# A change to a kernel

A Trainium2 kernel in Tile for eight cores. Each change is traced through the code before it is run; then its result is given, and at the end why.

## The inputs

From the reference program:

~~~python
D_MODEL = 1024
BATCH = 1
SEQ = 128
DEPTH = 1
DEC_BATCH = 1
DEC_SEQ = 1024
PAST_LEN = 128
GRID_W = 64
POOL_GROUPS = 4
POOL_GROUP_DIM = D_MODEL // 8
POOL_DIM = POOL_GROUPS * POOL_GROUP_DIM
POOL_WINDOWS = (2, 4, 8, 16)
DN_HEADS = 8
DN_HEAD_DIM = D_MODEL // DN_HEADS
DN_DIM = DN_HEADS * DN_HEAD_DIM
CONV_K = 5
CHUNK = 64
N_BRANCH = 2
N_EXPERTS = 16
EXPERT_DIM = D_MODEL
EC_FACTOR = 2
EPS = 1e-6
OFF_POOL = 0
OFF_Q = OFF_POOL + POOL_DIM
OFF_K = OFF_Q + DN_DIM
OFF_V = OFF_K + DN_DIM
OFF_G = OFF_V + DN_DIM
OFF_BETA = OFF_G + DN_DIM
OFF_ALPHA = OFF_BETA + 2 * DN_HEADS
OFF_MERGE = OFF_ALPHA + 2 * DN_HEADS
IN_COLS = OFF_MERGE + N_BRANCH * D_MODEL
kernel_name = "hybrid_pool_deltanet_ec_diffusion_step"
~~~

The reference program's inputs, by name, type and shape, before any split over the cores:

~~~text
x_prompt: bfloat16 [1, 128, 1024]
x_sample: bfloat16 [1, 1024, 1024]
state_dn_fwd: bfloat16 [1, 1, 8, 128, 128]
state_dn_bwd: bfloat16 [1, 1, 8, 128, 128]
c: bfloat16 [1, 1024]
c_ctx: bfloat16 [1024]
ada_w: bfloat16 [1, 1024, 6144]
ada_b: bfloat16 [1, 6144]
norm1_g: bfloat16 [1, 1024]
norm2_g: bfloat16 [1, 1024]
w_in: bfloat16 [1, 1024, 6688]
pool_w: bfloat16 [1, 4, 128, 128]
pool_scale: bfloat16 [1, 512]
pool_proj: bfloat16 [1, 512, 1024]
dn_conv: bfloat16 [1, 5, 3072]
dn_a_log: bfloat16 [1, 2, 8]
dn_dt_bias: bfloat16 [1, 2, 8]
dn_onorm_g: bfloat16 [1, 128]
dn_proj: bfloat16 [1, 1024, 1024]
w_out: bfloat16 [1, 1024, 1024]
router_w: bfloat16 [1, 1024, 16]
exp_w_gate: bfloat16 [1, 16, 1024, 1024]
exp_w_up: bfloat16 [1, 16, 1024, 1024]
exp_w_down: bfloat16 [1, 16, 1024, 1024]
final_norm_g: bfloat16 [1024]
~~~

## The kernel

This version passes the check below. Parts that the changes do not touch are left out, as marked.

~~~python
import numpy as np
from concourse import mybir, bass
F32 = mybir.dt.float32
F16 = mybir.dt.float16
BF = mybir.dt.bfloat16
ACT = mybir.ActivationFunctionType
OP = mybir.AluOpType
AX = mybir.AxisListType
ALL = [list(range(8))]
EIGHT = ("core_a", "core_b", "hbm")
DBG = False
WIN = (2, 4, 8, 16)
def input_shard_spec():
    return {
        "exp_w_gate": (None, EIGHT, None, None),
        "exp_w_up": (None, EIGHT, None, None),
        "exp_w_down": (None, EIGHT, None, None),
    }
def _win(L, w):
    t = np.arange(L)
    lo = np.clip(t - w // 2, 0, L)
    hi = np.clip(t + w // 2, 0, L)
    m = np.zeros((L, L), np.float64)
    for i in range(L):
        m[i, lo[i]:hi[i]] = 1.0 / (hi[i] - lo[i])
    return m
def _consts():
    P = 128
# ... lines 29 to 42 left out
    c16["iota"] = np.tile(r[None, :], (P, 1)).astype(float)
# ... lines 44 to 51 left out
    def cat(c, dt):
        off, o = {}, 0
        for n in c:
            off[n] = o
            o += c[n].shape[1]
        return np.concatenate([c[n] for n in c], 1).astype(dt), off
# ... lines 58 to 66 left out
def kernel(tc, ins, outs):
    nc = tc.nc
    V, S, G, PE = nc.vector, nc.scalar, nc.gpsimd, nc.tensor
# ... lines 70 to 74 left out
    def dbg(name, ap):
        if not DBG:
            return
        t = nc.dram_tensor("dbg_" + name, list(ap.shape), ap.dtype)
        nc.sync.dma_start(out=t[:], in_=ap)
    pid = nc.partition_id()
    def coll(shared, sends):
        with tc.collective(replica_groups=ALL, shared_outs=[o for o, _, _ in sends], sems=1) as cc:
            (recv,) = cc.sems
            n = 0
            for o, i, kw in sends:
                n += cc.remote_dma_broadcast_einops(o, i, remote_sem=recv, **kw)
            cc.wait_inc(recv, n, acquire=[o for o, _, _ in sends])
    def coll_rs(out, in_, pat):
        with tc.collective(replica_groups=ALL, shared_outs=[out], shared_ins=[in_], sems=1) as cc:
            (recv,) = cc.sems
            n = cc.remote_dma_broadcast_einops(out, in_, remote_sem=recv, reduce=pat, op=OP.add)
            cc.wait_inc(recv, n, acquire=[out], acquire_for_writing=[in_])
    import contextlib
    with contextlib.ExitStack() as es:
        pers = es.enter_context(tc.tile_pool(name="pers", bufs=1))
        es.enter_context(tc.manual_schedule())
        psum = es.enter_context(tc.tile_pool(name="psum", bufs=8, space=bass.MemoryType.PSUM))
        def ps(cols=512, dt=F32, p=128):
            return psum.tile([p, cols], dt, name="ps", tag="ps")
        def T(pool, shape, dt, name, tag=None):
            return pool.tile(list(shape), dt, name=name, tag=tag or name)
        flip = [0]
        def evac(out, in_):
            flip[0] ^= 1
            if flip[0]:
                V.tensor_copy(out, in_)
            else:
                S.activation(out, in_, ACT.Copy)
        def r3(ap, n, f=128):
            return ap[:, 0:n * f].rearrange("p (j f) -> p j f", f=f)
        C16 = T(pers, a16.shape, F16, "C16")
        C32 = T(pers, a32.shape, F32, "C32")
        def c16(n):
            return C16[:, off16[n]:off16[n] + 128]
        def c32(n):
            return C32[:, off32[n]:off32[n] + 128]
        id16, id32, ones32, iota, ones16 = c16("ident"), c32("ident"), c32("ones"), c16("iota"), c16("ones")
        iotap = C32[:, off32["iotap"]:off32["iotap"] + 1]
        def cstart(sends):
            cm = tc.collective(replica_groups=ALL, shared_outs=[o for o, _, _ in sends], sems=1)
            cc = cm.__enter__()
            (recv,) = cc.sems
            n = 0
            for o, i, kw in sends:
                n += cc.remote_dma_broadcast_einops(o, i, remote_sem=recv, **kw)
            return cm, cc, recv, n, [o for o, _, _ in sends]
        def cwait(h):
            cm, cc, recv, n, o = h
            cc.wait_inc(recv, n, acquire=o)
            cm.__exit__(None, None, None)
        def cmulti(outs_, n):
            cm = tc.collective(replica_groups=ALL, shared_outs=outs_, sems=n)
            return cm, cm.__enter__()
        def csend(hm, i, sends):
            hm_cm, cc = hm
            return i, sum(cc.remote_dma_broadcast_einops(o, a_, remote_sem=cc.sems[i], **kw) for o, a_, kw in sends), [o for o, _, _ in sends]
        def cget(hm, w):
            i, n, o = w
            hm[1].wait_inc(hm[1].sems[i], n, acquire=o)
        def after(loads, h):
            for ld in loads:
                tc.add_manual_dep(ld.ins, h[1].last_trigger.ins.name, mybir.DependencyInfo(mybir.DependencyClass.Sync, mybir.DependencyReason.DATA), reason="send first")
        neghalf = T(pers, [128, 160], F32, "neghalf")
        V.memset(neghalf[:], -0.5)
        def rsqrt(out, in_, p=128):
            n = in_.shape[-1]
            G.tensor_tensor(out=out, in0=in_, in1=neghalf[0:p, 0:n], op=OP.pow)
# ... lines 148 to 153 left out
        recvP = T(pers, [64, 8, 144], F16, "recvP")
# ... lines 155 to 160 left out
        LB = T(pers, [128, 2, 16], F32, "LB")
        gF = T(pers, [128, 1024], BF, "gF")
        stS = T(pers, [128, 2, 128], BF, "stS")
        wp = es.enter_context(tc.tile_pool(name="wp", bufs=1))
        Wmh_ = T(wp, [128, 9, 1024], BF, "Wmh", tag="s2")
        Wdn_ = T(wp, [128, 9, 1024], BF, "Wdn", tag="s3")
        Wmh, Wdn = Wmh_[:, 0:8, :], Wdn_[:, 0:8, :]
        win = ins["w_in"][0].rearrange("(k p) f -> p k f", p=128)
        es2 = es.enter_context(contextlib.ExitStack())
        with tc.tile_pool(name="sh", bufs=1, side="right") as sh, contextlib.ExitStack() as fs:
            fl = contextlib.ExitStack()
            lp = fl.enter_context(tc.tile_pool(name="lp", bufs=1, side="left"))
            fa = contextlib.ExitStack()
            fr = fa.enter_context(tc.tile_pool(name="front", bufs=1, side="left"))
            xst = fa.enter_context(tc.tile_pool(name="xst", bufs=2, side="left"))
# ... lines 176 to 179 left out
            def rowload(q, r, lo, n, ap):
                q.dma_start(out=r[lo:lo + n, :], in_=ap.rearrange("(a b) -> a b", b=128))
            def xtile(t):
                xt = xst.tile([128, 1024], BF, name="xt", tag="xt", bufs=9)
                dma(out=xt[:], in_=ins["x_sample"][0, 128 * t:128 * t + 128, :] if t < 8 else ins["x_prompt"][0])
                return xt
            def halfload(dst, src):
                return [dma(out=dst[:, 0:8, 512 * q:512 * q + 512], in_=src[:, :, 512 * q:512 * q + 512]) for q in range(2)]
            W = {}
            def wload(pool, nm, e, tag=None, slots=8, h=None, cols_=None):
                if cols_:
                    w = T(pool, [128, cols_], BF, nm + str(e), tag)
                    W[nm, e] = w[:, 0:8192].rearrange("p (k f) -> p k f", k=8)
                else:
                    w = T(pool, [128, slots, 1024], BF, nm + str(e), tag)
                    W[nm, e] = w[:, 0:8, :]
                ld = halfload(W[nm, e], ins["exp_w_" + nm][0, e].rearrange("(k p) f -> p k f", p=128))
                if h is not None:
                    after(ld, h)
# ... lines 199 to 245 left out
            def lateload():
                Wpp = T(wp, [128, 4, 1024], BF, "Wpp", tag="s4")
                Wml = T(wp, [128, 8320], BF, "Wml", tag="s1")[:, 0:8192].rearrange("p (k f) -> p k f", k=8)
                halfload(Wml, win[:, :, 4640:5664])
                dma(out=Wpp[:], in_=ins["pool_proj"][0].rearrange("(k p) f -> p k f", p=128))
                return Wpp, Wml
            def warm(n):
                p = ps()
                for _ in range(n):
                    PE.matmul(p[:, 0:128], lhsT=id16, rhs=id16, start=True, stop=True)
# ... lines 256 to 267 left out
            def ada(w, nm, c0, g0):
                pm = ps()
                for m in range(nm):
                    for k in range(8):
                        PE.matmul(pm[:, 2 * m:2 * m + 2], lhsT=w[:, k, 128 * m:128 * m + 128], rhs=cnd[:, k, :], start=(k == 0), stop=(k == 7))
                mine = T(sh, [128, 2 * nm], F32, "mine%d" % g0)
                V.tensor_tensor(out=mine[:].rearrange("p (m a) -> p m a", a=2), in0=pm[:, 0:2 * nm].rearrange("p (m a) -> p m a", a=2),
                                in1=cols[:, c0:c0 + nm].unsqueeze(2).to_broadcast([128, nm, 2]), op=OP.add)
                return [(mod[:, g0:g0 + 8 * nm, :].rearrange("p (r m) a -> p r (m a)", r=8), mine[:], dict(repeat="R p f -> S p R f"))]
# ... lines 277 to 283 left out
            def sq(t):
                if t in (1, 5, 7):
                    jk = xst.tile([128, 1024], F16, name="jky", tag="jky", bufs=1)
                    V.scalar_tensor_tensor(out=jk[:], in0=xts[t][:], scalar=1.0, in1=xts[t][:], op0=OP.mult, op1=OP.mult, accum_out=ssx[:, t:t + 1])
                else:
                    jk = xst.tile([128, 1024], F16, name="jkx", tag="jkx", bufs=1)
                    S.activation(jk[:], xts[t][:], ACT.Square, accum_out=ssx[:, t:t + 1])
            def rs(lo, n):
                V.tensor_scalar(out=ssx[:, lo:lo + n], in0=ssx[:, lo:lo + n], scalar1=1.0 / 1024, scalar2=1e-6, op0=OP.mult, op1=OP.add)
                rsqrt(rx[:, lo:lo + n], ssx[:, lo:lo + n])
            def xn(t):
                xns[t] = xst.tile([128, 1024], F16, name="xn", tag="xn", bufs=5)
                V.tensor_scalar(out=xns[t][:], in0=xts[t][:], scalar1=rx[:, t:t + 1], scalar2=None, op0=OP.mult)
            def tp4(t0):
                bs = [ps(1024, F16) for _ in range(4)]
                for t in range(4):
                    for k in range(8):
                        o = 512 * (k % 2) + 128 * t
                        PE.transpose(bs[k // 2][:, o:o + 128], xns[t0 + t][:, 128 * k:128 * k + 128], id16)
                tps[t0] = bs
            def mod4(t0):
                for k in range(8):
                    o, i = h1[:, k, 128 * t0:128 * t0 + 512], tps[t0][k // 2][:, 512 * (k % 2):512 * (k % 2) + 512]
                    if k in (0, 1, 4, 5):
                        V.tensor_scalar(out=o, in0=i, scalar1=A1[:, k, 0:1], scalar2=mod[:, k, 0:1], op0=OP.mult, op1=OP.add)
                    else:
                        S.activation(o, i, ACT.Identity, scale=A1[:, k, 0:1], bias=mod[:, k, 0:1])
            def tp8():
                tps[8] = [ps(1024, F16), ps(1024, F16)]
                for k in range(8):
                    PE.transpose(tps[8][k % 2][:, 128 * k:128 * k + 128], xns[8][:, 128 * k:128 * k + 128], id16)
            def mod8():
                for k in range(8):
                    o, i = h1[:, k, 1024:1152], tps[8][k % 2][:, 128 * k:128 * k + 128]
                    if k % 2:
                        S.activation(o, i, ACT.Identity, scale=A1[:, k, 1:2], bias=mod[:, k, 1:2])
                    else:
                        V.tensor_scalar(out=o, in0=i, scalar1=A1[:, k, 1:2], scalar2=mod[:, k, 1:2], op0=OP.mult, op1=OP.add)
            pqs, pgs = {}, {}
            def projq(m, lo, n):
                p = pqs[m, lo] = ps()
                for k in range(8):
                    PE.matmul(p[:, 0:n], lhsT=Wq[:, k, m, :], rhs=h1[:, k, lo:lo + n], start=(k == 0), stop=(k == 7))
            def evq(m, lo, n, eng):
                o = 2 + lo if lo < 1024 else 1030
                if eng is S:
                    S.activation(prj[:, m, o:o + n], pqs[m, lo][:, 0:n], ACT.Copy)
                else:
                    V.tensor_copy(prj[:, m, o:o + n], pqs[m, lo][:, 0:n])
            def projg(t, nt):
                p = ps()
                for j in range(nt):
                    for k in range(8):
                        PE.matmul(p[:, 196 * j:196 * j + 196], lhsT=h1[:, k, 128 * (t + j):128 * (t + j) + 128], rhs=Wg[:, k, :], start=(k == 0), stop=(k == 7))
                pgs[t] = p[:, 0:196 * nt].rearrange("p (j f) -> p j f", f=196), nt
            def evg(t):
                pv, nt = pgs[t]
                S.activation(sgo[:, t:t + nt, :], pv[:, :, 0:128], ACT.Silu)
                V.tensor_copy(ab[:, t:t + nt, :], pv[:, :, 128:132])
                V.tensor_copy(u[:, t:t + nt, :], pv[:, :, 132:196])
# ... lines 344 to 349 left out
            sc = T(sh, [128, 3, 18], F16, "sc")
            qkt = T(lp, [128, 4, 9, 128], F16, "qkt")
            qn, kn, knT, qnT = qkt[:, 0], qkt[:, 1], qkt[:, 2], qkt[:, 3]
            X, XT = {}, {}
            def m3(b):
                return c16("m%d" % b).unsqueeze(1).to_broadcast([128, 3, 128])
            cps = {}
            def conv(t):
                base = 128 * t if t < 8 else 1028
                p = ps()
                for m in (1, 0, 2):
                    for j in range(5):
                        PE.matmul(p[:, 128 * m:128 * m + 128], lhsT=prj[:, m, base + j:base + j + 128], rhs=dg[:, 5 * m + j, :], start=(j == 0), stop=(j == 4))
                cps[t] = p
            def csilu(t):
                S.activation(qkv[:, t, :], cps[t][:, 0:384], ACT.Silu)
            def nrm(t):
                for m in range(2):
                    jk = lp.tile([128, 128], F16, name="jks", tag="jks", bufs=2)
                    q = qkv[:, t, 128 * m:128 * m + 128]
                    V.scalar_tensor_tensor(out=jk[:], in0=q, scalar=(128.0 if m == 0 else 1.0), in1=q, op0=OP.mult, op1=OP.mult, accum_out=ssq[:, t, m:m + 1])
            def bcf(ap):
                return ap.unsqueeze(2).to_broadcast([128, ap.shape[1], 128])
            rq16 = T(sh, [128, 9, 2], F16, "rq16")
            def nrm2(t0):
                sl = slice(t0, t0 + 3)
                V.tensor_tensor(out=ssq[:, sl, :], in0=ssq[:, sl, :], in1=epsT[:], op=OP.add)
                G.tensor_tensor(out=rq16[:, sl, :].rearrange("p t m -> p (t m)"), in0=ssq[:, sl, :].rearrange("p t m -> p (t m)"), in1=neghalf[:, 0:6], op=OP.pow)
            def nrm3(t0):
                sl = slice(t0, t0 + 3)
                V.tensor_tensor(out=kn[:, sl, :], in0=qkv[:, sl, 128:256], in1=bcf(rq16[:, sl, 1]), op=OP.mult)
                V.tensor_tensor(out=qn[:, sl, :], in0=qkv[:, sl, 0:128], in1=bcf(rq16[:, sl, 0]), op=OP.mult)
            kps = {}
            def ktr(t0):
                p = kps[t0] = ps(1024, F16)
                for j in range(3):
                    PE.transpose(p[:, 128 * j:128 * j + 128], kn[:, t0 + j, :], id16)
                    PE.transpose(p[:, 384 + 128 * j:512 + 128 * j], qn[:, t0 + j, :], id16)
                V.tensor_copy(qkt[:, 2:4, t0:t0 + 3, :], p[:, 0:768].rearrange("p (m j f) -> p m j f", m=2, f=128))
            def kkm(t0):
                pk = ps()
                pq = ps()
                for j in range(3):
                    t = t0 + j
                    PE.matmul(pk[:, 128 * j:128 * j + 128], lhsT=knT[:, t, :], rhs=knT[:, t, :], start=True, stop=True)
                    PE.matmul(pq[:, 128 * j:128 * j + 128], lhsT=knT[:, t, :], rhs=qnT[:, t, :], start=True, stop=True)
                kps[t0] = pk, pq
            def scl(t0):
                sl = slice(t0, t0 + 3)
                for d in range(2):
                    xl = slice(9 * d + t0, 9 * d + t0 + 3)
                    V.scalar_tensor_tensor(out=sc[:, 0, xl], in0=eg[:, xl], scalar=-1.0, in1=rq16[:, sl, 1], op0=OP.mult, op1=OP.mult)
                    V.tensor_tensor(out=sc[:, 1, xl], in0=kd[:, xl], in1=rq16[:, sl, 1], op=OP.mult)
                    V.tensor_tensor(out=sc[:, 2, xl], in0=eg[:, xl], in1=rq16[:, sl, 0], op=OP.mult)
                for d in range(2):
                    xl = slice(9 * d + t0, 9 * d + t0 + 3)
                    for n, (o, lo) in enumerate(((KW, 128), (kdec, 128), (qdec, 0))):
                        G.tensor_tensor(out=o[:, xl, :], in0=qkv[:, sl, lo:lo + 128], in1=bcf(sc[:, n, xl]), op=OP.mult)
            def mats(t0):
                pk, pq = kps[t0]
                pkb = iv.tile([128, 3, 128], F16, name="pkb", tag="pkb", bufs=2)
                pq16 = iv.tile([128, 3, 128], F16, name="pq16", tag="pq16", bufs=2)
                for j in range(3):
                    x = 9 + t0 + j
                    S.activation(pkb[:, j, :], pk[:, 128 * j:128 * j + 128], ACT.Copy, scale=nbeta[:, x:x + 1])
                S.activation(pq16[:], r3(pq, 3), ACT.Copy)
                kps[t0] = pk, pkb, pq16
            def matsd(t0):
                pk, pkb, pq16 = kps[t0]
                for j in range(3):
                    x = t0 + j
                    V.scalar_tensor_tensor(out=NLT[:, x, :], in0=dTs[t0][:, j, :], scalar=nbeta[:, x:x + 1], in1=pk[:, 128 * j:128 * j + 128], op0=OP.mult, op1=OP.mult)
                V.tensor_tensor(out=NLT[:, 9 + t0:12 + t0, :], in0=dTs[9 + t0][:], in1=pkb[:], op=OP.mult)
                for d in range(2):
                    x0 = 9 * d + t0
                    G.tensor_tensor(out=attT[:, x0:x0 + 3, :], in0=dTs[x0][:], in1=pq16[:], op=OP.mult)
                xas = []
                for d in range(2):
                    x0 = 9 * d + t0
                    xas.append(iv.tile([128, 3, 128], F16, name="xa", tag="xa", bufs=2))
                    V.tensor_tensor(out=xas[d][:], in0=NLT[:, x0:x0 + 3, :], in1=m3(1), op=OP.mult)
                for d in range(2):
                    x0 = 9 * d + t0
                    XT[x0] = iv.tile([128, 3, 128], F16, name="XT", tag="XT")
                    V.tensor_tensor(out=XT[x0][:], in0=xas[d][:], in1=id16.unsqueeze(1).to_broadcast([128, 3, 128]), op=OP.add)
            def xini(t0):
                for d in range(2):
                    x0 = 9 * d + t0
                    X[x0] = iv.tile([128, 3, 128], F16, name="X", tag="X")
                    p = ps(1024, F16)
                    for j in range(3):
                        PE.transpose(p[:, 128 * j:128 * j + 128], XT[x0][:, j, :], id16)
                    S.activation(X[x0][:], r3(p, 3), ACT.Copy)
            alB = T(sh, [128, 2, 2], BF, "alB")
            sq(0), sq(1)
# ... lines 445 to 479 left out
            projq(2, 0, 512)
            dg = T(lp, [128, 15, 128], F16, "dg")
            for j in range(15):
                G.tensor_scalar(out=dg[:, j, :], in0=id16, scalar1=cols[:, 42 + j:43 + j], scalar2=0.0, op0=OP.mult, op1=OP.add)
# ... lines 484 to 501 left out
            def d2(ap):
                return ap[:].rearrange("p (d t) -> p d t", d=2)
# ... lines 504 to 515 left out
            pg = ps()
            PE.matmul(pg[:, 0:9], lhsT=c32("trif"), rhs=gg[:, 0:9], start=True, stop=True)
            PE.matmul(pg[:, 9:18], lhsT=c32("trib"), rhs=gg[:, 9:18], start=True, stop=True)
            PE.matmul(pg[:, 18:36], lhsT=ones32, rhs=gg[:], start=True, stop=True)
            gc = T(sh, [128, 36], F32, "gc")
            ngc = T(sh, [128, 18], F32, "ngc")
# ... lines 522 to 541 left out
            def dt(t0):
                for d in range(2):
                    x0 = 9 * d + t0
                    pb = ps()
                    dT = lp.tile([128, 3, 128], F16, name="dT", tag="dT", bufs=6)
                    PE.matmul(pb[:, 0:384], lhsT=gst[:], rhs=selb[:, 18 + x0:21 + x0].unsqueeze(2).to_broadcast([128, 3, 128]), start=True, stop=False)
                    for j in range(3):
                        PE.matmul(pb[:, 128 * j:128 * j + 128], lhsT=selb[:, x0 + j:x0 + j + 1].to_broadcast([128, 128]), rhs=gst[:], start=False, stop=False)
                    PE.matmul(pb[:, 0:384], lhsT=idbf[:], rhs=mkb[:, d, :].unsqueeze(1).to_broadcast([128, 3, 128]), start=False, stop=True)
                    S.activation(dT[:], r3(pb, 3), ACT.Exp)
                    dTs[x0] = dT
# ... lines 553 to 557 left out
            projq(1, 1024, 128), projq(0, 1024, 128), projq(2, 1024, 128)
            evq(2, 512, 512, V)
            for m in (1, 0, 2):
                evq(m, 1024, 128, V)
            V.tensor_copy(hown[:, :, 0:128], h1[:, :, bass.ds(pid * 128, 128)])
            V.tensor_copy(hown[:, :, 128:144], h1[:, :, bass.ds(pid * 16 + 1024, 16)])
            dbg("h1", h1[:])
            fa.close()
            fr = fl.enter_context(tc.tile_pool(name="front2", bufs=1, side="left", reuse_waits="tile"))
            bl = fs.enter_context(tc.tile_pool(name="bl", bufs=1, side="right", reuse_waits="tile"))
            iv = fl.enter_context(tc.tile_pool(name="inv", bufs=7, side="left", reuse_waits="tile"))
            KW = T(bl, [128, 18, 128], F16, "KW")
            kdec = T(bl, [128, 18, 128], F16, "kdec")
            qdec = T(bl, [128, 18, 128], F16, "qdec")
            attT = T(bl, [128, 18, 128], F16, "attT")
            NLT = T(fr, [128, 18, 128], F16, "NLT")
            XF = T(bl, [128, 18, 128], F16, "XF")
            def merge(W, o, c0, n):
                p = ps()
                for j in range(n):
                    for k in range(8):
                        PE.matmul(p[:, 144 * j:144 * j + 144], lhsT=W[:, k, 128 * (c0 + j):128 * (c0 + j) + 128], rhs=hown[:, k, :], start=(k == 0), stop=(k == 7))
                S.activation(tA[:, o + c0:o + c0 + n, :], r3(p, n, 144), ACT.Tanh, scale=0.5)
            xin = {}
            def poolmm():
                sendP = T(lp, [64, 8, 144], F16, "sendP")
                pps = [ps(), ps(), ps()]
                for n in range(2):
                    for t in range(8):
                        PE.matmul(pps[n][0:64, :], lhsT=u[:, t, :], rhs=Pm[:, 1024 * t + 512 * n:1024 * t + 512 * n + 512], start=(t == 0), stop=(t == 7))
                PE.matmul(pps[2][0:64, 0:128], lhsT=u[:, 8, :], rhs=Pm[:, 8192:8320], start=True, stop=True)
                for n in range(2):
                    S.activation(sendP[:, 4 * n:4 * n + 4, 0:128], pps[n][0:64, :].rearrange("p (r t) -> p r t", r=4), ACT.Copy)
                V.tensor_copy(sendP[:, :, 128:144], pps[2][0:64, 0:128].rearrange("p (r t) -> p r t", r=8))
                hP = cstart([(recvP[:], sendP[:], dict(rearrange="R p S f -> S p R f"))])
                xin["hP"] = hP
            def cv(t):
                conv(t)
                csilu(t)
            cv(0), cv(1), cv(2)
            nrm(0), nrm(1), nrm(2)
            nrm2(0)
            cv(3), cv(4)
            nrm(3), nrm(4)
            nrm3(0)
            cv(5)
            nrm(5)
            nrm2(3)
            cv(6)
            ktr(0)
            nrm(6)
            cv(7)
            kkm(0)
            nrm(7)
            cv(8)
            mats(0)
            nrm3(3)
            nrm(8)
            nrm2(6)
            poolmm()
            ktr(3)
            matsd(0)
            kkm(3)
            mats(3)
            merge(Wmh, 8, 0, 3)
            xini(0)
            nrm3(6)
            ktr(6)
            kkm(6)
            merge(Wmh, 8, 3, 3)
            matsd(3)
            mats(6)
            xini(3)
            merge(Wmh, 8, 6, 2)
            matsd(6)
            xini(6)
            dbg("qkv", qkv[:])
            dbg("NLT", NLT[:])
            Wout = []
            def wout():
                Wout.append(T(wp, [128, 8320], BF, "Wout", tag="s1")[:, 0:8192].rearrange("p (k f) -> p k f", k=8))
                halfload(Wout[0], ins["w_out"][0].rearrange("(k p) f -> p k f", p=128))
            pT = T(sh, [128, 4, 144], F16, "pT")
            def poolw():
                p = ps()
                p_ = ps()
                for g in range(4):
                    q = (p, p_)[g // 2][:, 144 * (g % 2):144 * (g % 2) + 144]
                    for h in range(2):
                        PE.matmul(q, lhsT=Wpw[:, 2 * g + h, :], rhs=recvP[:, 2 * g + h, :], start=(h == 0), stop=(h == 1))
                for g in range(4):
                    q = (p, p_)[g // 2][:, 144 * (g % 2):144 * (g % 2) + 144]
                    V.tensor_scalar(out=pT[:, g, :], in0=q, scalar1=cols[:, 38 + g:39 + g], scalar2=None, op0=OP.mult)
            def poolp(c0, n):
                pa = ps()
                for j in range(n):
                    cs = slice(128 * (c0 + j), 128 * (c0 + j) + 128)
                    for k in range(4):
                        PE.matmul(pa[:, 144 * j:144 * j + 144], lhsT=xin["W"][0][:, k, cs], rhs=pT[:, k, :], start=(k == 0), stop=(k == 3))
                V.scalar_tensor_tensor(out=aT[:, c0:c0 + n, :], in0=tA[:, c0:c0 + n, :], scalar=1.0, in1=r3(pa, n, 144), op0=OP.add, op1=OP.mult)
            WrA = T(pers, [128, 8, 2, 16], F32, "WrA")
            G1h = T(pers, [128, 8, 2], F32, "G1h")
            def small():
                V.scalar_tensor_tensor(out=A2[:], in0=mod[:, 32:40, :], scalar=1.0, in1=cols[:, 30:38].unsqueeze(2).to_broadcast([128, 8, 2]), op0=OP.add, op1=OP.mult)
                V.tensor_scalar(out=G1h[:], in0=mod[:, 16:24, :], scalar1=0.5, scalar2=None, op0=OP.mult)
                V.tensor_copy(Wr[:], Wr16[:])
                for a in range(2):
                    V.tensor_tensor(out=WrA[:, :, a, :], in0=Wr[:], in1=A2[:, :, a:a + 1].to_broadcast([128, 8, 16]), op=OP.mult)
            LBr = T(sh, [2, 16], F32, "LBr")
            def small2():
                p = ps()
                for k in range(8):
                    PE.matmul(p[0:2, 0:16], lhsT=mod[:, 24 + k, :], rhs=Wr[:, k, :], start=(k == 0), stop=(k == 7))
                V.tensor_copy(LBr[:], p[0:2, 0:16])
            def small3():
                p = ps()
                for a in range(2):
                    PE.matmul(p[:, 16 * a:16 * a + 16], lhsT=id32[0:2, a:a + 1].to_broadcast([2, 128]), rhs=LBr[:], start=True, stop=True)
                V.tensor_copy(LB[:].rearrange("p a e -> p (a e)"), p[:, 0:32])
            def sgon():
                V.tensor_tensor(out=sgo[:], in0=sgo[:], in1=onB[:].unsqueeze(1).to_broadcast([128, 9, 128]), op=OP.mult)
            def xtr():
                p1 = ps(1024, BF)
                p2 = ps(1024, BF)
                for k in range(8):
                    PE.transpose(p1[:, 128 * k:128 * k + 128], xs[:, 128 * k:128 * k + 128], idbf[:])
                    PE.transpose(p2[:, 16 * k:16 * k + 16], xp[:, 128 * k:128 * k + 128], idbf[0:16, 0:16])
                V.tensor_copy(xT[:, :, 0:128], p1[:].rearrange("p (k t) -> p k t", k=8))
                V.tensor_copy(xT[:, :, 128:144], p2[:, 0:128].rearrange("p (k t) -> p k t", k=8))
                cwait(xin["hP"])
                xin["hM"] = cstart(ada(adaB, 4, 18, 16))
                xin["W"] = lateload()
            def g0load():
                wload(wp, "gate", 0, "s2", 9)
            fills = {2: [xtr, lambda: [scl(t) for t in (0, 6, 3)]], 4: [lambda: cwait(xin["hM"]), g0load], 8: [poolw, lambda: merge(xin["W"][1], 0, 0, 3), small],
                     16: [lambda: merge(xin["W"][1], 0, 3, 3), small2], 32: [lambda: merge(xin["W"][1], 0, 6, 2), small3, sgon, wout], 64: []}
            order = [0, 15, 3, 12, 6, 9]
            halves = (order[0:3], order[3:6])
            Ys, offs = {}, {}
            def offm(h, b):
                for x0 in h:
                    offs[x0] = iv.tile([128, 3, 128], F16, name="off", tag="off", bufs=7)
                    V.tensor_tensor(out=offs[x0][:], in0=NLT[:, x0:x0 + 3, :], in1=m3(b), op=OP.mult)
            def ystep(h, b):
                for x0 in h:
                    py = ps()
                    for j in range(3):
                        PE.matmul(py[:, 128 * j:128 * j + 128], lhsT=offs[x0][:, j, :], rhs=X[x0][:, j, :], start=True, stop=True)
                    Ys[x0] = iv.tile([128, 3, 128], F16, name="Y", tag="Y", bufs=6)
                    S.activation(Ys[x0][:], r3(py, 3), ACT.Copy)
            def xstep(h, b):
                for x0 in h:
                    Y = Ys[x0]
                    if b < 64:
                        px = ps()
                        X2 = iv.tile([128, 3, 128], F16, name="X", tag="X")
                        for j in range(3):
                            js = slice(128 * j, 128 * j + 128)
                            PE.matmul(px[:, js], lhsT=XT[x0][:, j, :], rhs=Y[:, j, :], start=True, stop=False)
                            PE.matmul(px[:, js], lhsT=id16, rhs=X[x0][:, j, :], start=False, stop=True)
                        S.activation(X2[:], r3(px, 3), ACT.Copy)
                        X[x0] = X2
                    pxt = ps()
                    for j in range(3):
                        PE.matmul(pxt[:, 128 * j:128 * j + 128], lhsT=Y[:, j, :], rhs=XT[x0][:, j, :], start=True, stop=True)
                    XT2 = iv.tile([128, 3, 128], F16, name="XT", tag="XT") if b < 64 else XF[:, x0:x0 + 3, :]
                    V.tensor_tensor(out=XT2[:, :, :], in0=r3(pxt, 3), in1=XT[x0][:], op=OP.add)
                    XT[x0] = XT2
            A, B = halves
            offm(A, 2)
            offm(B, 2)
            b = 2
            while b < 128:
                ystep(A, b)
                ystep(B, b)
                xstep(A, b)
                if b < 64:
                    offm(A, 2 * b)
                    offm(B, 2 * b)
                xstep(B, b)
                for f in fills[b]:
                    f()
                b *= 2
            fl.close()
            ex = es2.enter_context(tc.tile_pool(name="ex", bufs=1, side="left", reuse_waits="tile"))
            wload(ex, "up", 0, "u0", 9)
            wload(ex, "down", 0)
            bl = fs.enter_context(tc.tile_pool(name="bl2", bufs=1, side="right", reuse_waits="tile"))
            UW = T(bl, [128, 18, 256], F16, "UW")
            NQ = T(bl, [128, 8, 512], F16, "NQ")
            S16 = T(bl, [128, 18, 128], F16, "S16")
            S32 = T(bl, [128, 2, 128], F32, "S32")
            sendO = T(bl, [128, 8, 144], F16, "sendO")
            og = T(bl, [128, 9, 128], F16, "og")
            so = T(bl, [128, 9], F32, "so")
            ro = T(bl, [128, 9], F32, "ro")
            def xx(i):
                return (i, 16 - i) if i < 8 else (8, 17)
            def solve(i):
                p = ps()
                for n, x in enumerate(xx(i)):
                    PE.matmul(p[:, 256 * n:256 * n + 128], lhsT=XF[:, x, :], rhs=qkv[:, x % 9, 256:384], start=True, stop=True)
                    if i < 8:
                        PE.matmul(p[:, 256 * n + 128:256 * n + 256], lhsT=XF[:, x, :], rhs=KW[:, x, :], start=True, stop=True)
                w = 256 if i < 8 else 128
                for n, x in enumerate(xx(i)):
                    S.activation(UW[:, x, 0:w], p[:, 256 * n:256 * n + w], ACT.Copy, scale=beta[:, x:x + 1])
            def trans(i):
                p = ps()
                for n, x in enumerate(xx(i)):
                    o = 256 * n
                    PE.matmul(p[:, o:o + 128], lhsT=UW[:, x, 128:256], rhs=kdec[:, x, :], start=True, stop=True)
                    PE.matmul(p[:, o + 128:o + 256], lhsT=qdec[:, x, :], rhs=id16, start=True, stop=False)
                    PE.matmul(p[:, o + 128:o + 256], lhsT=UW[:, x, 128:256], rhs=attT[:, x, :], start=False, stop=True)
                if i % 2:
                    V.tensor_copy(NQ[:, i, :], p[:])
                else:
                    S.activation(NQ[:, i, :], p[:], ACT.Copy)
            def chain(i):
                pp = []
                for d, x in enumerate(xx(i)):
                    p = ps()
                    PE.matmul(p[:, 0:128], lhsT=kdec[:, x, :], rhs=UW[:, x, 0:128], start=True, stop=False)
                    PE.matmul(p[:, 0:128], lhsT=NQ[:, i, 256 * d:256 * d + 128], rhs=S16[:, x, :], start=False, stop=True)
                    pp.append(p)
                for d, x in enumerate(xx(i)):
                    V.scalar_tensor_tensor(out=S32[:, d, :], in0=S32[:, d, :], scalar=dl[:, x:x + 1], in1=pp[d][:, 0:128], op0=OP.mult, op1=OP.add)
                for d, x in enumerate(xx(i)):
                    S.activation(S16[:, x + (1 if d == 0 else -1), :], S32[:, d, :], ACT.Copy)
            ops = {}
            def outp(tt):
                p = ps()
                for j, t in enumerate(tt):
                    seq = []
                    for d in range(2):
                        x = 9 * d + t
                        seq.append((attT[:, x, :], UW[:, x, 0:128]))
                        if t < 8:
                            i = t if d == 0 else 7 - t
                            seq.append((NQ[:, i, 256 * d + 128:256 * d + 256], S16[:, x, :]))
                    for i, (l, r) in enumerate(seq):
                        PE.matmul(p[:, 128 * j:128 * j + 128], lhsT=l, rhs=r, start=(i == 0), stop=(i == len(seq) - 1))
                for j, t in enumerate(tt):
                    jk = bl.tile([128, 128], F16, name="jko", tag="jko", bufs=2)
                    S.activation(jk[:], p[:, 128 * j:128 * j + 128], ACT.Square, accum_out=so[:, t:t + 1])
                ops[tt] = p
            def outs_(tt):
                p = ops[tt]
                lo, st = tt[0], (tt[-1] - tt[0] if len(tt) > 1 else 1)
                sl = slice(lo, lo + st * len(tt) - (st - 1), st)
                V.tensor_scalar(out=so[:, sl], in0=so[:, sl], scalar1=1.0 / 128, scalar2=1e-6, op0=OP.mult, op1=OP.add)
                rsqrt(ro[:, sl], so[:, sl])
            def outg(tt):
                p = ops[tt]
                for j, t in enumerate(tt):
                    V.scalar_tensor_tensor(out=og[:, t, :], in0=p[:, 128 * j:128 * j + 128], scalar=ro[:, t:t + 1], in1=sgo[:, t, :], op0=OP.mult, op1=OP.mult)
            for d in range(2):
                V.tensor_copy(S32[:, d, :], st0[:, d, :])
                V.tensor_copy(S16[:, 0 if d == 0 else 16, :], st0[:, d, :])
            solve(0), solve(1)
            trans(0)
# ... lines 819 to 821 left out
            for i in range(7):
                for n in ((3, 8), (4,), (5,), (6,), (7,))[i] if i < 5 else ():
                    solve(n)
                chain(i)
# ... lines 826 to 833 left out
                if i >= 3:
                    tt = (3, 4) if i == 3 else (6 - i, i + 1)
                    outp(tt)
                    pend.append(tt)
# ... lines 838 to 847 left out
            for t in (3, 4, 2, 5, 1, 6, 8, 0, 7):
                PE.transpose(pa_[:, 128 * t:128 * t + 128] if t < 8 else pb_[:, 0:128], og[:, t, :], id16)
            V.tensor_copy(sendO[:, 1:4, 0:128], pa_[:, 128:512].rearrange("p (j f) -> p j f", f=128))
            S.activation(sendO[:, 4:7, 0:128], pa_[:, 512:896].rearrange("p (j f) -> p j f", f=128), ACT.Copy)
            V.tensor_copy(sendO[:, :, 128:144], pb_[:, 0:128].rearrange("p (j f) -> p j f", f=16))
            S.activation(sendO[:, 0, 0:128], pa_[:, 0:128], ACT.Copy)
            V.tensor_copy(sendO[:, 7, 0:128], pa_[:, 896:1024])
            dbg("og", og[:])
            hO = cstart([(recvO[:], sendO[:], dict(rearrange="R p S f -> S p R f"))])
            poolp(0, 3), poolp(3, 3), poolp(6, 2)
            for d in range(2):
                x = 9 * d + 8
                p = ps()
                PE.matmul(p[:, 0:128], lhsT=kdec[:, x, :], rhs=UW[:, x, 0:128], start=True, stop=True)
                evac(stS[:, d, :], p[:, 0:128])
            cwait(hO)
        bk = es.enter_context(tc.tile_pool(name="bk", bufs=1, side="right", reuse_waits="tile"))
        bt = es.enter_context(tc.tile_pool(name="bt", bufs=2, side="right", reuse_waits="tile"))
        wload(ex, "gate", 1, None, 8, hO)
        Wout = Wout[0]
        TK = ((0, slice(0, 128)), (1, slice(128, 144)))
        def bcm(ap, tk):
            return ap.to_broadcast([128, ap.shape[1], tk.stop - tk.start])
        GRP = ((0, 3), (3, 3), (6, 2))
        x1T = T(bk, [128, 8, 144], F32, "x1T")
        mx = T(bk, [128, 8, 144], F16, "mx")
        for c0, n in GRP:
# ... lines 875 to 879 left out
            m2 = bt.tile([128, 3, 144], F16, name="m2", tag="m2")
# ... lines 881 to 883 left out
        for h in range(2):
            p = ps()
            for j in range(4):
                PE.matmul(p[:, 128 * j:128 * j + 128], lhsT=mod[:, 28 - 4 + 4 * h + j, 0:1].to_broadcast([128, 128]), rhs=id32, start=True, stop=True)
            S.activation(B2b[:, 512 * h:512 * h + 512], p[:], ACT.Copy)
        nid = T(bk, [128, 128], F16, "nid")
        V.tensor_scalar(out=nid[:], in0=id16, scalar1=-1.0, scalar2=None, op0=OP.mult)
        nxt = T(bk, [128, 9], F32, "nxt")
        for t in range(9):
            V.tensor_scalar(out=nxt[:, t:t + 1], in0=iotap, scalar1=-1.0, scalar2=(1023.0 - 128 * t if t < 8 else 127.0), op0=OP.mult, op1=OP.add)
        dbg("mx", mx[:])
        xa = T(bk, [128, 8, 144], BF, "xa", tag="h16")
        RT = ((128, 0), (16, 128))
# ... lines 897 to 906 left out
        def sqx(i, h, lo, hi):
            jk = bt.tile([128, 512], F16, name="jk2", tag="jk2")
            S.activation(jk[:, lo:hi], px[h][:, lo:hi], ACT.Square, accum_out=sx[:, i:i + 1])
            jk = bt.tile([128, 512], F16, name="jk2", tag="jk2")
            S.activation(jk[0:16, lo:hi], pxp[h][0:16, lo:hi], ACT.Square, accum_out=sxp[:, i:i + 1])
        def routers(c0, n):
            for k in range(c0, c0 + n):
                PE.matmul(prl[0], lhsT=x1T[:, k, 0:128], rhs=WrA[:, k, 0, :], start=(k == 0), stop=(k == 7))
                PE.transpose(px[k // 4][:, 128 * (k % 4):128 * (k % 4) + 128], x1T[:, k, 0:128], id32)
                PE.transpose(pxp[k // 4][0:16, 128 * (k % 4):128 * (k % 4) + 128], x1T[:, k, 128:144], id32)
            if c0 == 0:
                sqx(0, 0, 0, 384)
            elif c0 == 3:
                sqx(1, 0, 384, 512), sqx(2, 1, 0, 256)
            else:
                sqx(3, 1, 256, 512)
        for i, (c0, n) in enumerate(GRP):
            pa = ps() if i else pa0
            for j in range(n):
                cs = slice(128 * (c0 + j), 128 * (c0 + j) + 128)
# ... lines 927 to 934 left out
            for k in range(c0, c0 + n):
                for a, tk in TK:
                    if k % 2:
                        S.activation(xa[:, k, tk], x1T[:, k, tk], ACT.Copy, scale=A2[:, k, a:a + 1])
                    else:
                        G.tensor_scalar(out=xa[:, k, tk], in0=x1T[:, k, tk], scalar1=A2[:, k, a:a + 1], scalar2=0.0, op0=OP.mult, op1=OP.add)
        routers(*GRP[2])
# ... lines 942 to 952 left out
        V.tensor_reduce(out=rts[0][:, 2:3], in_=sx[:], axis=AX.X, op=OP.add)
        V.tensor_reduce(out=rts[1][0:16, 2:3], in_=sxp[:], axis=AX.X, op=OP.add)
# ... lines 955 to 959 left out
        for a, np_, rt, lg, dst in R01:
            V.tensor_reduce(out=rt[0:np_, 2:3], in_=lg[0:np_, :], axis=AX.X, op=OP.max, negate=True)
        for a, np_, rt, lg, dst in R01:
            S.activation(dst[:], lg[0:np_, :], ACT.Exp, bias=rt[0:np_, 2:3], accum_out=rt[0:np_, 3:4])
# ... lines 964 to 968 left out
        HA = T(wp, [128, 9, 1024], F16, "HA", tag="s3")
        hH = cmulti([affA[:, 0:8, :], affA[:, 8, :], HA[:, 0:8, :], HA[:, 8, :]], 3)
        wA = csend(hH, 0, [(affA[:, 0:8, :], aff[:], dict(repeat="R p f -> S p R f")),
                           (affA[:, 8, :], affp[:], dict(repeat="R p f -> S (R p) f"))])
        mh = T(bk, [128, 1024], F16, "mh")
        mhp = T(bk, [16, 1024], F16, "mhp")
# ... lines 975 to 983 left out
        for h in range(2):
            S.activation(x1[:, 512 * h:512 * h + 512], px[h][:], ACT.Copy)
            S.activation(x1p[:, 512 * h:512 * h + 512], pxp[h][0:16, :], ACT.Copy)
        V.tensor_tensor(out=hp[:], in0=xa[:, :, 128:144], in1=prb[:, 0:16].unsqueeze(1).to_broadcast([128, 8, 16]), op=OP.mult)
        V.tensor_tensor(out=hp[:], in0=hp[:], in1=mod[:, 24:32, 1:2].to_broadcast([128, 8, 16]), op=OP.add)
        wH0 = csend(hH, 1, [(HA[:, 0:8, :], mh[:], dict(repeat="R p f -> S p R f"))])
        cget(hH, wA)
        dbg("affA", affA[:])
# ... lines 992 to 996 left out
        SQ = T(bk, [128, 2, 1152], F16, "SQ")
        ST = T(bk, [128, 2, 1152], F16, "ST")
# ... lines 999 to 1001 left out
        def bcast(j):
            for t0, n in ((0, 4), (4, 4), (8, 1)):
                p = ps()
                for i in range(n):
                    PE.transpose(p[:, 128 * i:128 * i + 128], af2[:, t0 + i, j:j + 1].to_broadcast([128, 128]), id32)
                if t0 == 4 and j == 0:
                    V.tensor_copy(affB[:, j, 512:1024], p[:])
                else:
                    S.activation(affB[:, j, 128 * t0:128 * (t0 + n)], p[:, 0:128 * n], ACT.Copy)
        cms = {}
        def compare(j):
            for t in range(9):
                a = af2[:, t, j:j + 1]
                w = 1024 - 128 * t if t < 8 else 128
                lo = 128 * t
                cm = cms[j, t] = T(bk, [128, w], F16, "cm%d" % t)
                V.scalar_tensor_tensor(out=cm[:, 0:128], in0=affB[:, j, lo:lo + 128], scalar=a, in1=c16("triu"), op0=OP.is_le, op1=OP.mult, accum_out=rsum[:, j, 1, t:t + 1])
                if w > 128:
                    V.tensor_scalar(out=cm[:, 128:w], in0=affB[:, j, lo + 128:1024], scalar1=a, scalar2=None, op0=OP.is_le)
                    S.activation(jkr[:, 0:w - 128], cm[:, 128:w], ACT.Copy, accum_out=rsum[:, j, 0, t:t + 1])
            V.tensor_tensor(out=rsum[:, j, 1, :], in0=rsum[:, j, 1, :], in1=nxt[:], op=OP.subtract)
            V.tensor_tensor(out=ncnt[:, j, :], in0=rsum[:, j, 0, :], in1=rsum[:, j, 1, :], op=OP.add)
# ... lines 1024 to 1038 left out
        def onehot(j):
            pr = prs[j]
            for h, n in ((0, 512), (1, 512), (2, 128)):
                V.tensor_scalar(out=SQ[:, j, 512 * h:512 * h + n], in0=pr[h][:, 0:n], scalar1=iotap, scalar2=None, op0=OP.is_equal)
            for h, n in ((0, 512), (1, 512), (2, 128)):
                G.tensor_tensor(out=ST[:, j, 512 * h:512 * h + n], in0=SQ[:, j, 512 * h:512 * h + n], in1=affB[:, j, 512 * h:512 * h + n], op=OP.mult)
# ... lines 1045 to 1058 left out
        def select(e):
            for c0, n in GRP:
                p = ps()
                for j in range(n):
                    cs = slice(128 * (c0 + j), 128 * (c0 + j) + 128)
                    for t in range(8):
                        PE.matmul(p[:, 144 * j:144 * j + 128], lhsT=HA[:, t, cs], rhs=Sm[:, e, t, :], start=(t == 0), stop=(t == 7))
                    PE.matmul(p[:, 144 * j + 128:144 * j + 144], lhsT=HA[:, 8, cs], rhs=Sp[:, e, :], start=True, stop=True)
                if c0 == 3:
                    V.tensor_copy(xsT[:, e, c0:c0 + n, :], r3(p, n, 144))
                else:
                    S.activation(xsT[:, e, c0:c0 + n, :], r3(p, n, 144), ACT.Copy)
        hids = {}
        def gu(e, c0, n):
# ... lines 1073 to 1081 left out
            sg = bt.tile([128, 432], F32, name="sg", tag="sg")
# ... lines 1083 to 1085 left out
        def down(e, c0):
            if c0 == 0:
                yTs[e] = T(bk, [128, 8, 144], F16, "yT", tag="h16")
            p = ps()
            for j in range(2):
                cs = slice(128 * (c0 + j), 128 * (c0 + j) + 128)
                for k in range(8):
                    PE.matmul(p[:, 144 * j:144 * j + 144], lhsT=W["down", e][:, k, cs], rhs=hids[e][:, k, :], start=(k == 0), stop=(k == 7))
            for a, tk in TK:
                V.tensor_tensor(out=yTs[e][:, c0:c0 + 2, tk], in0=r3(p, 2, 144)[:, :, tk], in1=bcm(mod[:, 40 + c0:42 + c0, a:a + 1], tk), op=OP.mult)
        yss = {}
        def ytr(e, h):
            if h == 0:
                yss[e] = T(bk, [128, 1024], F16, "ys", tag="mh"), T(bk, [16, 1024], F16, "ysp", tag="mhp")
            ys, ysp = yss[e]
            p1 = ps(1024, F16)
            for i in range(4):
                k = 4 * h + i
                PE.transpose(p1[:, 128 * i:128 * i + 128], yTs[e][:, k, 0:128], id16)
                PE.transpose(p1[0:16, 512 + 128 * i:640 + 128 * i], yTs[e][:, k, 128:144], id16)
            hs = slice(512 * h, 512 * h + 512)
            S.activation(ys[:, hs], p1[:, 0:512], ACT.Copy)
            V.tensor_copy(ysp[:, hs], p1[0:16, 512:1024])
        def ysends(e, hs):
            ys, ysp = yss[e]
            return [(ysA[e][:, 0:8, hs], ys[:, hs], dict(repeat="R p f -> S p R f")),
                    (ysA[e][:, 8, hs], ysp[:, hs], dict(repeat="R p f -> S (R p) f"))]
        ysA = {}
        def combine(e, h):
            hs = slice(512 * h, 512 * h + 512)
            pp = ps()
            PE.matmul(pp[0:16, :], lhsT=recvTp[:, e, :], rhs=ysA[e][:, 8, hs], start=True, stop=True)
            pf = ps()
            for r in range(8):
                PE.matmul(pf[:], lhsT=recvT[:, r, e, :], rhs=ysA[e][:, r, hs], start=(r == 0), stop=(r == 7))
            V.tensor_tensor(out=x1p[:, hs], in0=x1p[:, hs], in1=pp[0:16, :], op=OP.add)
            V.tensor_tensor(out=x1[:, hs], in0=x1[:, hs], in1=pf[:], op=OP.add)
# ... lines 1123 to 1183 left out
        FN = ((0, x1, yo, 128), (1, x1p, yop, 16))
        def fsq(h):
            hs = slice(512 * h, 512 * h + 512)
            for a, xx, oo, np_ in FN[::-1]:
                jk = bt.tile([128, 512], F16, name="jk2", tag="jk2")
                S.activation(jk[0:np_, :], xx[:, hs], ACT.Square, accum_out=sf[0:np_, a, h:h + 1])
            for a, xx, oo, np_ in FN:
                (G if a else V).tensor_tensor(out=xx[:, hs], in0=xx[:, hs], in1=gF[0:np_, hs], op=OP.mult)
# ... lines 1192 to 1207 left out
~~~

## The check

Each version is built for the chip and then run in the instruction-level simulator with its race detector on. The run must end, and the outputs must be finite and agree with the reference within bounds. A version can fail by a data race, a semaphore race, a deadlock, NaN or inf, wrong values, a read of memory that it has not written, or a refusal by the build. The simulator fills memory that was never written with NaN and refuses most reads of bytes that still belong to an earlier tile. Tile gives a tile its slot at its first write; tiles of one tag take their slots in the order in which the code first writes them, while other ready work may be reordered; a deadlock over slots is found when the kernel is built. The race detector takes semaphore waits and drains, with what follows from them, as order. Queue order serves between TensorE's matmuls and transposes, except in the row-tile case below; on another engine it does not order a compute instruction's write after an earlier compute instruction's read, whatever the distance. It also counts as data races, when nothing orders them, two engines on one PSUM bank and 32-partition quadrant, reads included; two matmuls from different row tiles of one tiling mode into one bank and quadrant; and two Pool instructions in which different Q7 cores both read or both write the same 16 partitions, the cores being counted from each operand's start partition. A wait on an engine's compute instruction covers its earlier compute instructions. Most reads of SBUF or PSUM bytes last written under another tensor's name are refused, padding included.

## Change 1, to the kernel above

~~~diff
--- before.py
+++ after.py
@@ -579,18 +579,17 @@
                         PE.matmul(p[:, 144 * j:144 * j + 144], lhsT=W[:, k, 128 * (c0 + j):128 * (c0 + j) + 128], rhs=hown[:, k, :], start=(k == 0), stop=(k == 7))
                 S.activation(tA[:, o + c0:o + c0 + n, :], r3(p, n, 144), ACT.Tanh, scale=0.5)
             xin = {}
-            def poolmm():
-                sendP = T(lp, [64, 8, 144], F16, "sendP")
-                pps = [ps(), ps(), ps()]
-                for n in range(2):
-                    for t in range(8):
-                        PE.matmul(pps[n][0:64, :], lhsT=u[:, t, :], rhs=Pm[:, 1024 * t + 512 * n:1024 * t + 512 * n + 512], start=(t == 0), stop=(t == 7))
-                PE.matmul(pps[2][0:64, 0:128], lhsT=u[:, 8, :], rhs=Pm[:, 8192:8320], start=True, stop=True)
-                for n in range(2):
-                    S.activation(sendP[:, 4 * n:4 * n + 4, 0:128], pps[n][0:64, :].rearrange("p (r t) -> p r t", r=4), ACT.Copy)
-                V.tensor_copy(sendP[:, :, 128:144], pps[2][0:64, 0:128].rearrange("p (r t) -> p r t", r=8))
-                hP = cstart([(recvP[:], sendP[:], dict(rearrange="R p S f -> S p R f"))])
-                xin["hP"] = hP
+            sendP = T(lp, [64, 8, 144], F16, "sendP")
+            def poolmm(n):
+                p = ps()
+                for t in range(8):
+                    PE.matmul(p[0:64, :], lhsT=u[:, t, :], rhs=Pm[:, 1024 * t + 512 * n:1024 * t + 512 * n + 512], start=(t == 0), stop=(t == 7))
+                S.activation(sendP[:, 4 * n:4 * n + 4, 0:128], p[0:64, :].rearrange("p (r t) -> p r t", r=4), ACT.Copy)
+                if n:
+                    p = ps()
+                    PE.matmul(p[0:64, 0:128], lhsT=u[:, 8, :], rhs=Pm[:, 8192:8320], start=True, stop=True)
+                    S.activation(sendP[:, :, 128:144], p[0:64, 0:128].rearrange("p (r t) -> p r t", r=8), ACT.Copy)
+                    xin["hP"] = cstart([(recvP[:], sendP[:], dict(rearrange="R p S f -> S p R f"))])
             def cv(t):
                 conv(t)
                 csilu(t)
@@ -609,28 +608,26 @@
             cv(7)
             kkm(0)
             nrm(7)
+            mats(0)
             cv(8)
-            mats(0)
             nrm3(3)
+            poolmm(0)
             nrm(8)
             nrm2(6)
-            poolmm()
             ktr(3)
             matsd(0)
+            merge(Wmh, 8, 0, 3)
             kkm(3)
             mats(3)
-            merge(Wmh, 8, 0, 3)
+            nrm3(6)
+            poolmm(1)
+            ktr(6)
             xini(0)
-            nrm3(6)
-            ktr(6)
+            matsd(3)
+            merge(Wmh, 8, 3, 3)
             kkm(6)
-            merge(Wmh, 8, 3, 3)
-            matsd(3)
             mats(6)
             xini(3)
-            merge(Wmh, 8, 6, 2)
-            matsd(6)
-            xini(6)
             dbg("qkv", qkv[:])
             dbg("NLT", NLT[:])
             Wout = []
@@ -691,8 +688,8 @@
                 wload(wp, "gate", 0, "s2", 9)
             fills = {2: [xtr, lambda: [scl(t) for t in (0, 6, 3)]], 4: [lambda: cwait(xin["hM"]), g0load], 8: [poolw, lambda: merge(xin["W"][1], 0, 0, 3), small],
                      16: [lambda: merge(xin["W"][1], 0, 3, 3), small2], 32: [lambda: merge(xin["W"][1], 0, 6, 2), small3, sgon, wout], 64: []}
-            order = [0, 15, 3, 12, 6, 9]
-            halves = (order[0:3], order[3:6])
+            first = ([0, 9, 3], [12, 6, 15])
+            last = ([0, 15, 3], [12, 6, 9])
             Ys, offs = {}, {}
             def offm(h, b):
                 for x0 in h:
@@ -723,18 +720,26 @@
                     XT2 = iv.tile([128, 3, 128], F16, name="XT", tag="XT") if b < 64 else XF[:, x0:x0 + 3, :]
                     V.tensor_tensor(out=XT2[:, :, :], in0=r3(pxt, 3), in1=XT[x0][:], op=OP.add)
                     XT[x0] = XT2
-            A, B = halves
+            A, B = first
             offm(A, 2)
-            offm(B, 2)
+            merge(Wmh, 8, 6, 2)
+            matsd(6)
+            ystep(A, 2)
+            offm(B[0:2], 2)
+            xini(6)
+            offm(B[2:3], 2)
             b = 2
             while b < 128:
-                ystep(A, b)
+                if b > 2:
+                    ystep(A, b)
                 ystep(B, b)
                 xstep(A, b)
+                C = B
                 if b < 64:
+                    A, B = last if b == 32 else first
                     offm(A, 2 * b)
                     offm(B, 2 * b)
-                xstep(B, b)
+                xstep(C, b)
                 for f in fills[b]:
                     f()
                 b *= 2
~~~

### Trace

1. Diff in order.
 - Hunk 1: `sendP` (pool lp, [64, 8, 144] F16) is created outside the function. `poolmm` becomes `poolmm(n)` with one or two `ps` tiles per call instead of three at once. The copy into `sendP[:, :, 128:144]` moves from Vector to Scalar. `cstart` runs only when `n` is 1.
 - Hunk 2: the calls of `mats(0)`, `poolmm`, `merge`, `nrm3(6)`, `ktr(6)`, `matsd(3)` and `kkm(6)` change order. `merge(Wmh, 8, 6, 2)`, `matsd(6)` and `xini(6)` leave this list.
 - Hunk 3: `order`/`halves` become `first` and `last`.
 - Hunk 4: before the loop come `offm(A, 2)`, the moved merge, `matsd(6)`, `ystep(A, 2)`, `offm(B[0:2], 2)`, `xini(6)` and `offm(B[2:3], 2)`. The loop skips `ystep(A, 2)`, changes halves at b=32, and calls `xstep(C, b)`. Tags touched: ps (8), X and XT (7), off (7), Y (6), xa, pkb and pq16 (2 each), dT (6).

2. Is `sendP` fully written before the send? `poolmm(0)` writes rows 0:4, columns 0:128. `poolmm(1)` writes rows 4:8, columns 0:128, then all eight rows, columns 128:144. That is 8 × 144 per partition, on partitions 0 to 63, all by Scalar. The `cstart` line follows and reads `sendP[:]`, a tracked read, so the send waits on Scalar's last write. Both calls stand in the list, `poolmm(0)` first. Covered.

3. Are the operands legal? `S.activation(sendP[:, :, 128:144], p[0:64, 0:128].rearrange(...), ACT.Copy)` reads fp32 PSUM and writes F16 SBUF; the Trainium skill's PSUM page lets ScalarE read PSUM at any element-aligned dtype. Shapes are [64, 8, 16] on both sides. The tail matmul writes columns 0:128 of partitions 0:64 with `start=True`, and exactly those are read. The rebinding of `p` inside `if n:` comes after the first tile's read has been emitted. No fault.

4. Do the inputs of `poolmm` still exist? `u` and `Pm` are filled in left-out lines before this section; `evg` writes `u`. `Wml` (tag s1) is created in `lateload`, called from `xtr` at b=2, after `poolmm(1)`. Whether `Pm` shares that tag is left out, but its last read still precedes. `xin["hP"]` is set by `poolmm(1)` and read by `cwait(xin["hP"])` in `xtr`, so the key exists, and hP still opens before hM. One start, one wait: counts unchanged.

5. Is every stage after its producer? For t0=0: `ktr(0)`, `kkm(0)`, `mats(0)`, `matsd(0)`, `xini(0)`. For t0=3: `nrm2(3)`, `nrm3(3)`, `ktr(3)`, `kkm(3)`, `mats(3)`, `matsd(3)`, `xini(3)`. For t0=6: `nrm(6)`, `nrm(7)`, `nrm(8)`, `nrm2(6)`, `nrm3(6)`, `ktr(6)`, `kkm(6)`, `mats(6)`, then `matsd(6)` and `xini(6)` in hunk 4. `kps[t0]` is keyed by t0, so `ktr(6)` between other groups overwrites nothing foreign. `mats(0)` before `cv(8)` needs only `kkm(0)`, which precedes.

6. PSUM slots, counting live tiles in program order. `kkm(0)` holds 2; `mats(0)` lets `pq` go; 1 stays (`pk`) through `cv(8)` and `poolmm(0)`, each adding one at a time, and `ktr(3)`. `matsd(0)` releases it. `kkm(3)` 2, `mats(3)` leaves 1, `poolmm(1)` and `ktr(6)` add one at a time, `xini(0)` likewise, `matsd(3)` releases. The peak stays well below 8, and each releasing reader is written before the reuse. No slot cycle.

7. Small tags. The third `pkb`/`pq16` is written in `mats(6)`, after `matsd(0)` has read the first pair. `xa` takes two per `matsd`, each consumed inside it. `dT` has six tiles for six groups, so later reading of `dTs[6]` and `dTs[15]` blocks nothing; lp closes at `fl.close()` after the loop.

8. Do the pre-loop calls read written data? `offm(A, 2)` with A = [0, 9, 3] reads NLT groups 0, 9 and 3, from `matsd(0)` and `matsd(3)`. `ystep(A, 2)` reads X[0], X[9], X[3], from `xini(0)` and `xini(3)`. `offm(B[0:2], 2)` is 12 and 6: 12 from `matsd(3)`, 6 from `matsd(6)`, just above. 15 also comes from `matsd(6)`. `ystep(B, 2)` needs X[6] and X[15], from `xini(6)`. All precede.

9. X slots. First writes: 0, 9, 3, 12, 6, 15 fill six of seven. At b=2 `xstep(A)` writes new 0 in slot seven; new 9 needs one back, and old X[0] has its last reads in `ystep(A, 2)` and in the `px` matmuls for 0. New 3 follows old 9, new 12 old 3, new 6 old 12, new 15 old 6. The rewriting order equals the creation order, so even strict rotation finds the released slot. b=4 to 32 repeat it with `first`. XT runs the same way: creation 0, 9, 3, 12, 6, 15, then replacements in that order, old read by the add that writes the new.

10. off and Y. Six off tiles exist at b=2; `offm(A, 4)` takes the seventh slot, then those released by `ystep(A, 2)`; `offm(B, 4)` follows `ystep(B, 2)`. Could `offs[x0]` be overwritten before use? Both ysteps of round b are emitted before the next offm. Y: three from the pre-loop `ystep(A, 2)`, three from B, six in all; the next `ystep(A, 4)` comes after `xstep(A, 2)` and `xstep(C, 2)`. Fits.

11. The half change. For b=2 to 16, A, B = `first` and C is `first[1]`. At b=32 `ystep` and `xstep(A, 32)` use `first`; C = [12, 6, 15]; then A, B = `last` with `offm(..., 64)` over [0, 15, 3] and [12, 6, 9]. NLT is not rewritten, so this is safe although `xstep(C, 32)` is still to come. That call covers 12, 6, 15, so with [0, 9, 3] every group is updated once. At b=64 both ysteps read finished X; C = [12, 6, 9], and `xstep` fills all six XF groups. No group is skipped or doubled. The off slots at this change were all released by the two ysteps of b=32.

12. Moved readers against reuse: `merge(Wmh, 8, 6, 2)` still precedes `g0load` (tag s2, b=4). `attT` groups 6 and 15, written on Pool in `matsd(6)`, precede `scl` in `fills[2]` and the later `trans` and `outp` (partly left out). Pool's instructions there span all 128 partitions, so cores match. All engines follow one program order, the collective included, so, with the slot counts of steps 6 to 11, no queue waits on something written later.

13. Weighing: no fault follows from any step. The riskiest new access is the split production of `sendP` with the send behind `poolmm(1)`; it is closed by the `cstart` line standing after the last `S.activation` into `sendP[:, :, 128:144]`. Next is the change of halves at b=32, closed by `C = B` taken before the reassignment. The forecast is that the version passes.

Verdict before the run: it passes the check (chance of passing: 91 in 100).

### Result

The version passed the check.

## Why change 1 passed

A near version read memory that it had not written, or went out of bounds:

~~~text
concourse.bass_interp.WorkerFailure: Worker process crashed during simulation: 1 (exit code 1), 2 (exit code 1), 3 (exit code 1), 4 (exit code 1), 5 (exit code 1), 6 (exit code 1), 7 (exit code 1), 8 (exit code 1)
Worker 1 raised RuntimeError: Attempt to read data for sbuf tensor XF_780 (id: 112) accessed memory that's uninitialized
(The other workers' errors are in this exception's `raised`, and on stderr.)
~~~

From that version to this one:

~~~diff
--- before.py
+++ after.py
@@ -735,9 +735,10 @@
                 ystep(B, b)
                 xstep(A, b)
-                A, B = last if b == 32 else first
+                C = B
                 if b < 64:
+                    A, B = last if b == 32 else first
                     offm(A, 2 * b)
                     offm(B, 2 * b)
-                xstep(first[1] if b < 64 else B, b)
+                xstep(C, b)
                 for f in fills[b]:
                     f()
~~~

The easiest place to break is the regrouping at the last round, because `first` and `last` pair the groups differently.

At b=32, `C = B` saves [12, 6, 15] before `A, B = last if b == 32 else first`, so `xstep(C, 32)` finishes the round that `ystep` began. At b=64 the reassignment is skipped, being under `if b < 64:`. `xstep(A, 64)` takes [0, 15, 3] and `xstep(C, 64)` takes [12, 6, 9], so all six three-chunk parts of `XF` are written.

The near version reassigned on every round. At b=64 it ran `xstep(A, b)` over [0, 15, 3], then set A, B to `first`. `first[1] if b < 64 else B` therefore gave [12, 6, 15]: part 15 twice, part 9 not at all, leaving `XF` chunks 9, 10 and 11 unwritten. `solve(5)`, `solve(6)` and `solve(7)` read chunks 11, 10 and 9, likely the read behind "XF_780 ... uninitialized"; the message names no reader.

The deciding rule comes from the code (`XF` is written only by `xstep` at b=64) and from the check's refusal of unwritten reads. The rest holds too: both `poolmm` calls fill `sendP` before `cstart`, and X is replaced in its creation order.

On a chip. No chip run of this version is shown, and a pass in the simulator leaves that open.

The trace in hindsight. The forecast was right. Step 11 decided it: it ran the half change at b=32 and b=64 and counted six `XF` groups, the place where the near version failed.

Step 13 ranked `sendP` first and the half change second; the near run shows the half change was the place that broke.

Step 4 leaves open whether `Pm` shares a tag, its lines being left out. Step 12's remark that all engines follow one program order rests on the printed `tc.manual_schedule()`. The pass settles the slot doubts of steps 6, 7, 9 and 10. For the open point it shows only that it did no harm in the simulator; it does not tell whether `Pm` shares a tag.

To carry over. When a loop regroups its work between rounds, list the members that each call handles in the switching round and in the last one, and check that every slice of the final output is written exactly once.
